# A change to a kernel

A Trainium2 kernel in raw Bass. Each change is traced through the code before it is run; then its result is given, and at the end why.

## The inputs

From the reference program:

~~~python
D_MODEL = 1024
BATCH = 1
SEQ = 256
DEPTH = 1
CHUNK = 64
HG_HEADS = 8
HG_DK = 64
HG_DV = 64
HG_WIDTH = HG_HEADS * HG_DK
CONV_WIDTH = 512
CONV_K = 3
N_BRANCH = 2
PEER_HEADS = 8
PEER_NKEYS = 128
PEER_N = PEER_NKEYS * PEER_NKEYS
PEER_QDIM = 256
PEER_HALF = PEER_QDIM // 2
PEER_TOPK = 16
PEER_BLOCK = 128
EPS = 1e-6
IN_SPLITS = [HG_WIDTH] * 4 + [CONV_WIDTH] * 3 + [N_BRANCH * D_MODEL]
IN_COLS = sum(IN_SPLITS)
DEPTH_2 = 2
HEAD_DIM = 64
SB_HEADS = 8
SB_WIDTH = SB_HEADS * HEAD_DIM
POOL_WINDOWS = (2, 4, 8, 16)
POOL_WIDTH = D_MODEL // 2
POOL_GROUP = POOL_WIDTH // len(POOL_WINDOWS)
EVEN_IN = 3 * SB_WIDTH + POOL_WIDTH
EVEN_MIX = SB_WIDTH + POOL_WIDTH
MOBA_HEADS = D_MODEL // HEAD_DIM
MOBA_WIDTH = MOBA_HEADS * HEAD_DIM
MOBA_BLOCK = 256
MOBA_TOPK = 3
MOBA_QCHUNK = 16
Q_BLOCK = 128
D_FF = 2816
N_EVEN = (DEPTH_2 + 1) // 2
N_ODD = DEPTH_2 // 2
RMS_EPS = 1e-6
_drawn_inputs = setup_inputs
def setup_inputs(seed=0):
    out = dict(first_inputs(seed))
    for name, value in second_inputs(seed + 1).items():
        if name != "x":
            out[name + "_2"] = value
    return out
def setup_inputs(seed=0):
    import zlib
    import numpy as np
    out = dict(_drawn_inputs(seed))
    spreads = {}
    factors = {'hg_lb_logits': 3.942, 'hg_out_norm_g': 3.575, 'norm_ffn_g': 2.842}
    for name, (base, spread) in spreads.items():
        noise = np.random.default_rng([zlib.crc32(name.encode()), seed]).standard_normal(out[name].shape)
        drawn = base * np.exp(spread * noise) if base else spread * noise
        out[name] = __import__('jax').numpy.asarray(drawn.astype(out[name].dtype))
    for name, factor in factors.items():
        out[name] = (out[name] * factor).astype(out[name].dtype)
    return out
~~~

## The kernel

This version passes the check below. Parts that the changes do not touch are left out, as marked.

~~~python
from contextlib import ExitStack
import numpy as np
import concourse.bass as bass
from concourse import mybir
from concourse.alu_op_type import AluOpType as ALU
STOP = None
ACT = mybir.ActivationFunctionType
AX_X = mybir.AxisListType.X
F32 = mybir.dt.float32
F32R = mybir.dt.float32r
U32 = mybir.dt.uint32
BF16 = mybir.dt.bfloat16
P = 128
T = 256
D = 1024
KT = D // P
# ... lines 17 to 30 left out
RING = 4
# ... lines 32 to 34 left out
STREAM = [
    ("w_in", 44), ("branch", 8), ("w_out", 8), ("wquery", 16), ("peer", 2 * NKEYS),
# ... lines 37 to 41 left out
GAINS = ["norm_mix_g", "norm_ffn_g", "norm_final_g", "norm_ffn1_0", "norm_mix_0", "norm_ffn2_0",
# ... lines 43 to 70 left out
    dist1 = np.concatenate([np.broadcast_to(t - s - P, (P, P)), dist0], 1)
    dist = np.concatenate([dist0, dist1], 1).astype(np.float32)
    inv = [1.0 / np.minimum(np.arange(T) + 1, w) for w in WINDOWS]
    inv = np.broadcast_to(np.concatenate(inv).astype(np.float32), (P, 4 * T))
    return np.concatenate([np.eye(P, dtype=np.float32), from_here, past_consts, dist, inv], 1)
# ... lines 76 to 81 stand in the diff
SHUFFLED = {"even_in": 16, "qkv": 16}
EARLY, U_BUFFERS = 20, 4
EARLY_IN_CHOICE = 10
EARLY_AT = {7: 0, 10: 1, 12: 2, 15: 3}
EARLY_AT_END = 3
# ... lines 87 to 91 left out
RAW, W_HI, W_LO = 0, RING * D, 2 * RING * D
H_HI = 3 * RING * D
# ... lines 94 to 103 left out
EARLY_U = H_SCALED - U_BUFFERS * D
# ... lines 105 to 109 left out
def stream_plan():
    names = [n for n, _ in STREAM]
# ... lines 112 to 123 left out
    after = first["peer"] + 2 * NKEYS
    return {name: n - EARLY if n >= after else n for name, n in first.items()}, at - EARLY
def tile_readers(first):
    order = []
    order += ["dve"] * PLAIN + ["act"] * (20 - PLAIN) + ["dve"] * 8 + ["act"] * 16
# ... lines 129 to 136 left out
def build(nc, stream, x_in, cols_in, ones_in, keys_in, wpool_in, mixc_in, attc_in, out):
# ... lines 138 to 143 left out
    for name, n in (("w_in", 44), ("branch", 8), ("w_out", 8), ("wquery", 16), ("even_in", 16),
# ... lines 145 to 163 left out
        return n
    def second_slab(s):
        return first["peer"] + LOOP_STEPS + s
    def slab_of(name, i):
        return first[name] + i
# ... lines 169 to 174 stand in the diff
        return tile[:, 2 * (j % 2) + half, :]
    def pair_buf(c, tt):
        return tile[:, 2 * (c // 2 % 2) + tt, :]
    def reads(engine, j):
        return sum(r == engine for r in readers[:j + 1])
    with ExitStack() as ctx:
        def sb(name, at, shape, dt=F32):
            return nc.alloc_sbuf_tensor_at(name, [P] + shape, dt, offset=BASE + 4 * at)
        def sem(name):
            return ctx.enter_context(nc.semaphore(name))
        raw = sb("raw", RAW, [RING, D])
        w_hi = sb("w_hi", W_HI, [RING, D], F32R)
        w_lo = sb("w_lo", W_LO, [RING, D], F32R)
# ... lines 188 to 211 left out
        A = ARENA + 6656
        x_tokens = sb("x_tokens", A + 17472, [TT, D])
# ... lines 214 to 218 left out
        kk = sb("kk", A, [4, T])
# ... lines 220 to 225 left out
        uu = sb("uu", A + 7168, [4, T + 2])
# ... lines 227 to 231 left out
        S = sb("S", A + 19520, [4, 4, P])
        S_off = sb("S_off", A + 21568, [2, 4, P])
        lbw = sb("lbw", A + 22592, [8, 4])
# ... lines 235 to 242 left out
        h0 = sb("h0", A + 13376, [KT, T])
        x_gained = sb("x_gained", A + 17472, [KT, T])
        orr = sb("orr", ARENA + 5632, [4, T])
        early_u = sb("early_u", EARLY_U, [U_BUFFERS, D])
# ... lines 247 to 288 left out
        bv = sb("bv", A + 4096, [TT, D])
# ... lines 290 to 293 left out
        acc = ctx.enter_context(nc.psum_tensor("acc", [P, KT, T], F32))
        front = ctx.enter_context(nc.psum_tensor("front", [P, 2, 2 * T], F32))
        tile = ctx.enter_context(nc.psum_tensor("tile", [P, 4, T], F32))
        banks = acc[:, :, :].rearrange("p (b a) t -> p b (a t)", b=4)
        fronts = front[:, :, :]
        borrowed = {i: banks[:, i, 0:T] for i in (2, 3)}
        landed = [sem(f"slab_landed{i}") for i in range(RING)]
        hi_ready = sem("slab_hi_ready")
        lo_ready = sem("slab_lo_ready")
# ... lines 303 to 309 stand in the diff
        first_sigmoids = sem("first_forget_sigmoids")
        mixc_landed = sem("mixer_constants_landed")
        keys_in_sem = sem("keys_landed")
        attc_sem = sem("attention_constants_landed")
# ... lines 314 to 354 left out
        lb_diff = sem("lb_diff")
        lb_exp = sem("lb_exp")
# ... lines 357 to 413 left out
        def head_bank(part):
            return banks[:, 2 + part % 2, :].rearrange("p (a t) -> p a t", a=2)
# ... lines 416 to 449 left out
        sum_at[1] = banks[:, 2, 0:T]
# ... lines 451 to 454 left out
        def n_umber(s):
            return (s - LOOP_STEPS) // 4 + 1
        def turned_x(k):
            return tile[:, k, :] if k < 4 else acc[:, k - 4, :]
# ... lines 459 to 468 stand in the diff
            sp.dma_start(mixc[:, :], mixc_in).then_inc(mixc_landed, 16)
            def load(n):
                sp.wait_ge(slab_used if n < RING + PLAIN else lo_ready, n + 1 - RING)
                sp.dma_start(raw[:, n % RING, :], stream[source(n), :, :]).then_inc(landed[n % RING], 16)
            def steady(a, b, shift=0):
                with sp.Fori(a // RING, b // RING) as turn:
                    for s in range(RING):
                        sp.wait_ge(lo_ready, turn * RING + (s + 1 - RING))
                        sp.dma_start(raw[:, s, :], stream[bass.ds(turn * RING + (s + shift), 1), :, :]
                                     .rearrange("a p n -> (a p) n")).then_inc(landed[s], 16)
            def load_early(j):
                if j >= U_BUFFERS:
                    sp.wait_ge(early_used, j + 1 - U_BUFFERS)
                of = first["peer"] + 2 * (LOOP_STEPS + j) - 1
                sp.dma_start(early_u[:, j % U_BUFFERS, :], stream[of, :, :]).then_inc(early_landed[j % U_BUFFERS], 16)
            def bring_back(s):
                if s >= LOOP_STEPS + 4:
                    sp.wait_ge(hid_ready, s - 3)
                sp.dma_start(early_buf(s), early_dram[s - LOOP_STEPS, :, :]).then_inc(early_back[s % 4], 16)
            def store_early(j):
                if j + U_BUFFERS < EARLY:
                    load_early(j + U_BUFFERS)
                sp.wait_ge(early_ready, j + 1)
                sp.dma_start(early_dram[j, :, :], early_out[:, j % 2, :]).then_inc(early_stored[j % 2], 16)
# ... lines 493 to 496 left out
            sp.wait_ge(slab_used, first["branch"] + 1)
# ... lines 498 to 507 left out
            sp.wait_ge(pick_used, T)
# ... lines 509 to 512 left out
            for half in early_stored:
                sp.wait_ge(half, 8 * EARLY)
# ... lines 515 to 533 left out
            for k in range(0, KT, 2):
                sp.wait_ge(result_ready, k // 2 + 1)
                sp.dma_start(out[:, k:k + 2, :],
                             (h32 if STOP is None else x)[:, k:k + 2, :]).then_inc(out_done, 16)
            sp.wait_ge(out_done, 16 * (KT // 2))
        @block.gpsimd
        def _(pool):
# ... lines 541 to 562 left out
        def _(act):
            own = [0]
            def link(ins):
                ins.then_inc(act_own, 1)
                own[0] += 1
                act.wait_ge(act_own, own[0])
            def split_hi(n, turn=None, per=0):
                if turn is None and n >= NSLAB:
                    return
                s = n % RING
                loads = n // RING + 1
                if turn is None:
                    act.wait_ge(landed[s], 16 * loads)
                    if n >= RING:
                        act.wait_ge(slab_used, n + 1 - RING)
                else:
                    act.wait_ge(landed[s], turn * (16 * per // RING) + 16 * loads)
                    act.wait_ge(slab_used, turn * per + (n + 1 - RING))
                nc.scalar.copy(w_hi[:, s, :], raw[:, s, :]).then_inc(hi_ready, 1)
            def root(q):
                act.wait_ge(sums, q + 1)
                if q == 2:
                    nc.scalar.activation(rstd[:, :], sum_at[q], ACT.Sqrt, scale=1.0 / D).then_inc(roots, 1)
# ... lines 586 to 601 left out
            def take(name, i, out, func=ACT.Copy, scale=1.0):
                j = tile_at[name] + i
                act.wait_ge(slab_used, slab_of(name, i) + 1)
                nc.scalar.activation(out, tile_buf(j), func, scale=scale).then_inc(tile_read["act"], 1)
# ... lines 606 to 611 left out
            def mlp(func, n0, steps, fronts_, done, after_first=None, split_two=True):
                per_step = fronts_ + 1
                def step(s, n, turn=None, turns=0):
# ... lines 615 to 633 left out
                    if not closing:
                        split_hi(n + fronts_ - 1 + RING, turn, slt)
# ... lines 636 to 639 left out
                    if closing:
                        split_hi(n - 1 + RING)
                        split_hi(n + RING)
                def last_step(s, n):
# ... lines 644 to 648 left out
                    split_hi(n + RING)
                    act.wait_ge(hid_ready, done + s + 1)
                    nc.scalar.copy(mid_hi[:, k, :], hid[:, k, :]).then_inc(mid_hi_ready, 1)
                    split_hi(n + 1 + RING)
                    split_hi(n + 2 + RING)
                def first_step(n):
                    k = 0
                    if split_two:
                        split_hi(n + RING)
# ... lines 658 to 661 left out
                    if split_two:
                        split_hi(n + 1 + RING)
# ... lines 664 to 672 left out
                if fronts_ == 2:
                    step(1, n)
                    split_hi(n + fronts_ + RING)
# ... lines 676 to 678 left out
                with act.Fori(0, loops) as turn:
                    for c in range(turns):
                        step(begin + c, m + c * per_step, turn, turns)
                        split_hi(m + c * per_step + fronts_ + RING, turn, turns * per_step)
                for s in range(begin + loops * turns, steps):
                    m = n + (s - 1) * per_step
                    if fronts_ == 2 and s == steps - 1:
                        last_step(s, m)
                        continue
                    step(s, m)
# ... lines 689 to 715 stand in the diff
                    take("w_in", i, qq[:, i - 4, :], ACT.Silu)
                elif i < MIX_V:
                    take("w_in", i, hgs[:, i - 8, :], ACT.Silu)
                elif i < MIX_V + 4:
                    if i % 2:
                        take_v("w_in", i - 1, i - MIX_V - 1, vv, False)
                elif i < 20:
                    take("w_in", i, cc[:, i - 16, :])
                elif i >= 28:
# ... lines 725 to 731 stand in the diff
                    nc.scalar.activation(lf[:, :, :], lf[:, :, :], ACT.Ln).then_inc(logf_ready, 1)
                l = (i - FIRST_LEVEL + 1) // 2
                if i >= FIRST_LEVEL - 1 and (i - FIRST_LEVEL) % 2 == 1 and l < 8:
                    act.wait_ge(level_diff, l + 1)
                    nc.scalar.activation(X[:, l % 2, :, :], X[:, l % 2, :, :], ACT.Exp).then_inc(level_exp, 1)
                if i == FIRST_LEVEL + 18:
                    act.wait_ge(tile_read["dve"], reads("dve", tile_at["w_in"] + 27))
# ... lines 739 to 743 left out
                if i == FIRST_LEVEL + 21:
                    act.wait_ge(o_sum, 1)
                    nc.scalar.activation(orr[:, :, :], acc[:, 0:4, :], ACT.Sqrt, scale=1.0 / DH,
# ... lines 747 to 751 left out
            for m in range(8):
                act.wait_ge(slab_used, n + m + 1)
                split_hi(n + m + RING)
# ... lines 755 to 757 left out
            for m in range(8):
                act.wait_ge(slab_used, n + m + 1)
                if m < 7:
                    split_hi(n + m + RING)
            late = n + 7 + RING
            if "peer" in first:
# ... lines 764 to 766 left out
                split_hi(late)
                n = first["wquery"]
                def early_gelu(j):
# ... lines 770 to 772 left out
                    nc.scalar.activation(early_out[:, j % 2, :], banks[:, j % 4, 0:T], ACT.Gelu)\
                        .then_inc(early_ready, 1)
                for i in range(16):
                    take("wquery", i, qT[:, i, :])
                    if i == 1:
                        root(1)
                        split_hi(n + RING)
# ... lines 780 to 783 left out
                    if i >= 1:
                        split_hi(n + i + RING)
# ... lines 786 to 790 left out
                nc.scalar.activation(gts[:, :, :, :], gts[:, :, :, :], ACT.Exp).then_inc(gate_exp, 1)
# ... lines 792 to 810 left out
                for turn in range(T // 16):
                    if turn == EARLY - EARLY_IN_CHOICE + 1:
                        for half in early_stored:
                            act.wait_ge(half, 8 * EARLY)
# ... lines 815 to 836 left out
            def turn_x():
                eps = cols[:, COL["eps"]:COL["eps"] + 1]
                nc.scalar.activation(token_rms[:, 0:1], eps, ACT.Sqrt)
                for tt in range(TT):
                    act.wait_ge(bank_done, 2 * tt + 1)
                    nc.scalar.copy(x_tokens[:, tt, 0:D // 2], banks[:, 2 * tt, :]).then_inc(x_tokens_by_act, 1)
# ... lines 843 to 846 left out
                def x_pair(pair):
# ... lines 848 to 858 left out
            for kind, i in layer_stages():
# ... lines 860 to 884 left out
                elif kind == "even":
# ... lines 886 to 896 left out
                    def stick_exp(g):
                        a, b = 4 * g, 4 * g + 4
                        act.wait_ge(stick_w, b)
                        nc.scalar.activation(az[:, a:b, :], az[:, a:b, :], ACT.Exp).then_inc(stick_e, 1)
# ... lines 901 to 994 left out
            else:
# ... lines 996 to 1003 left out
                nc.scalar.activation(final_rms.rearrange("p (a b) -> p a b", b=1), tile[:, 0:TT + 1:2, 0:1], ACT.Sqrt,
                                     scale=1.0 / D, bias=eps).then_inc(roots, 1)
# ... lines 1006 to 1011 left out
        def _(dve):
            own = [0]
            def link(ins):
                ins.then_inc(dve_own, 1)
                own[0] += 1
                dve.wait_ge(dve_own, own[0])
            def split_lo(n, turn=None, per=0):
                if turn is None and n >= NSLAB:
                    return
                s = n % RING
                dve.wait_ge(hi_ready, n + 1 if turn is None else turn * per + (n + 1))
                nc.vector.tensor_tensor(w_lo[:, s, :], raw[:, s, :], w_hi[:, s, :].bitcast(F32),
                                        ALU.subtract).then_inc(lo_ready, 1)
            def col(name, i=0):
                return cols[:, COL[name] + i:COL[name] + i + 1]
# ... lines 1027 to 1034 left out
            def inverse_rms(q, *slabs):
                add_squares(q)
                for slab in slabs:
                    split_lo(slab)
                dve.wait_ge(roots, q + 1)
                nc.vector.reciprocal(rstd[:, :], rstd[:, :]).then_inc(rstd_ready, 1)
                dve.wait_ge(rstd_ready, q + 1)
# ... lines 1042 to 1057 left out
            def take(name, i, out, scale=None):
                j = tile_at[name] + i
                dve.wait_ge(slab_used, slab_of(name, i) + 1)
                if scale is None:
                    ins = nc.vector.tensor_tensor(out, tile_buf(j), rstd[:, :], ALU.mult)
                else:
                    ins = nc.vector.scalar_tensor_tensor(out, tile_buf(j), scale, rstd[:, :], ALU.mult,
                                                         ALU.mult)
                ins.then_inc(tile_read["dve"], 1)
# ... lines 1067 to 1070 left out
            def mlp(n0, steps, fronts_, done, after_first=None, split_two=True):
                per_step = fronts_ + 1
                def step(s, n, turn=None, turns=0):
# ... lines 1074 to 1082 left out
                    if fronts_ == 2:
# ... lines 1084 to 1086 left out
                        if s >= 2:
                            wait(lows_out, wides(done) + s - 1)
                            nc.vector.tensor_tensor(to, fronts[:, :, 0:T], to, ALU.add).then_inc(parts_added, 1)
# ... lines 1090 to 1093 left out
                    else:
                        wait(lows_out, s + 1)
                        nc.vector.tensor_tensor(scaled[:, k, 0:T], fronts[:, k, 0:T], scaled[:, k, 0:T],
                                                ALU.add).then_inc(parts_added, 1)
# ... lines 1098 to 1117 left out
                def last_step(s, n):
# ... lines 1119 to 1121 left out
                    nc.vector.tensor_tensor(scaled[:, k, 0:T], fronts[:, 0, 0:T], scaled[:, k, 0:T],
                                            ALU.add).then_inc(parts_added, 1)
# ... lines 1124 to 1127 left out
                    link(nc.vector.tensor_tensor(scaled[:, k, T:2 * T], scaled[:, k, 0:T], rstd[:, :], ALU.mult))
# ... lines 1129 to 1132 left out
                    split_lo(n + RING)
# ... lines 1134 to 1136 left out
                    split_lo(n + 1 + RING)
                def first_step(n):
# ... lines 1139 to 1148 left out
                    if split_two:
                        split_lo(n + RING)
# ... lines 1151 to 1153 left out
                    if split_two:
                        split_lo(n + 1 + RING)
# ... lines 1156 to 1164 left out
                if fronts_ == 2:
                    step(1, n)
                    split_lo(n + fronts_ + RING)
# ... lines 1168 to 1170 left out
                with dve.Fori(0, loops) as turn:
                    for c in range(turns):
                        step(begin + c, m + c * per_step, turn, turns)
                        split_lo(m + c * per_step + fronts_ + RING, turn, turns * per_step)
                for s in range(begin + loops * turns, steps):
# ... lines 1176 to 1180 left out
                    if fronts_ == 2 or s != steps - 2:
                        split_lo(m + fronts_ + RING)
            def add_tile(name, m):
                j = tile_at[name] + m
                dve.wait_ge(slab_used, slab_of(name, m) + 1)
# ... lines 1186 to 1206 stand in the diff
                                        h_hi[:, k:k + 2, :].bitcast(F32), ALU.subtract).then_inc(nh_lo, 2)
            for k in range(0, KT, 2):
                scale_x("norm_mix_g", h32, h32_ready, [k, k + 1])
# ... lines 1210 to 1227 stand in the diff
                return v[:, :, 0, :], v[:, :, 1, :]
            seq = LEVELS + [128]
            def level_prepare(l):
                m = seq[l]
# ... lines 1232 to 1240 left out
                elif m == CHUNK:
# ... lines 1242 to 1246 left out
                else:
                    ends = bb[:, :, CHUNK - 1:T:CHUNK]
                    link(nc.vector.tensor_tensor(dec[:, :, 0:1], ends[:, :, 0:1], ends[:, :, 1:2], ALU.add))
                    for c, op, a, b in ((2, None, None, None),
                                        (3, ALU.add, None, ends[:, :, 2:3]),
# ... lines 1252 to 1257 left out
                        elif b is not None:
# ... lines 1259 to 1262 left out
            def level_operands(l):
# ... lines 1264 to 1268 left out
                k_lo = halves(kk[:, :, :], m)[0]
                nc.vector.tensor_tensor(x_up, x_up, q_up, ALU.mult)
                nc.vector.tensor_tensor(x_lo, x_lo, k_lo, ALU.mult).then_inc(level_ready, 1)
            def level_pick(l):
                if l == len(seq) - 1:
                    dve.wait_ge(level_done, 4 * l + 6)
                    nc.vector.tensor_copy(S_off[:, :, :, :],
                                          banks[:, 2:4, :].rearrange("p b (a t) -> p b a t", a=4))\
                        .then_inc(level_read, 1)
                    return
                for b in range(4):
                    dve.wait_ge(level_done, 4 * (l + 1) + b + 1)
                    if l < 0:
                        nc.vector.copy_predicated(
                            S[:, b, :, :], ident.bitcast(U32).unsqueeze(1).broadcast_to([P, 4, P]),
                            banks[:, b, :].rearrange("p (a t) -> p a t", a=4)).then_inc(level_read, 1)
# ... lines 1285 to 1288 left out
                    mask = upper(level_mask[m].bitcast(U32), 1).broadcast_to([P, 4, P // (2 * m), m])
                    nc.vector.copy_predicated(upper(S[:, b, :, :].rearrange("p a t -> p (a t)"), 4), mask,
                                              upper(banks[:, b, :], 4)).then_inc(level_read, 1)
            n = first["w_in"]
# ... lines 1293 to 1298 stand in the diff
                    link(ins)
                    ins = nc.vector.tensor_scalar(kk[:, i, :], lf[:, i, :], -1.0, 1.0, ALU.mult, ALU.add)
                    if i == 3:
                        ins.then_inc(forget_ready, 1)
                elif i < 8:
# ... lines 1304 to 1306 left out
                elif 20 <= i < 24:
# ... lines 1308 to 1310 left out
                    nc.vector.tensor_tensor(uu[:, c, 2:T + 2], tile_buf(j0 + i), cc[:, c, :],
                                            ALU.mult).then_inc(tile_read["dve"], 1)
                elif 24 <= i < 28:
# ... lines 1314 to 1324 left out
                if 20 <= i < 24:
                    c = i - 20
                    dve.wait_ge(tile_read["dve"], reads("dve", j0 + i))
                    link(nc.vector.tensor_scalar(conv[:, c, :], uu[:, c, 0:T], col("conv", c), None, ALU.mult))
                    for tap in (1, 2):
                        link(nc.vector.scalar_tensor_tensor(conv[:, c, :], uu[:, c, tap:tap + T],
                                                            col("conv", 4 * tap + c), conv[:, c, :],
                                                            ALU.mult, ALU.add))
                if i == FIRST_LEVEL - 1:
                    dve.wait_ge(mixc_landed, 16)
                    nc.vector.tensor_copy(eye[:, :], ident).then_inc(eye_ready, 1)
                    dve.wait_ge(logf_ready, 1)
                    for a in range(4):
                        ins = nc.vector.tensor_tensor_scan(bb[:, a, :], chunk_mask, lf[:, a, :], 0.0,
# ... lines 1339 to 1345 stand in the diff
                if i == FIRST_LEVEL + 19:
                    y_low(1, 4, 8)
                if FIRST_LEVEL + 21 <= i < FIRST_LEVEL + 25:
                    dve.wait_ge(o_root, 1)
                    a = i - FIRST_LEVEL - 21
                    link(nc.vector.reciprocal(orr[:, a, :], orr[:, a, :]))
                if i == FIRST_LEVEL + 25:
                    link(nc.vector.tensor_tensor(orr[:, :, :], fronts.rearrange("p b (a t) -> p (b a) t", a=2),
                                                 orr[:, :, :], ALU.mult))
                if i == FIRST_LEVEL + 26:
                    for a in range(4):
                        ins = nc.vector.scalar_tensor_tensor(y32[:, a, :], orr[:, a, :], col("out_g", a),
# ... lines 1358 to 1363 left out
            for m in range(8):
# ... lines 1365 to 1370 left out
                nc.vector.tensor_tensor(h32[:, m, :], h32[:, m, :], sq[:, m, :], ALU.add)\
                    .then_inc(merged_ready, 1)
                if m < 7:
                    split_lo(n + m + RING)
# ... lines 1375 to 1377 left out
            split_lo(n + 7 + RING)
            n = first["w_out"]
            for m in range(8):
                add_tile("w_out", m)
                if m < 7:
                    split_lo(n + m + RING)
            late = n + 7 + RING
            if "peer" in first:
                operand_lo(1, "norm_ffn_g")
                add_squares(1)
                split_lo(late)
# ... lines 1389 to 1441 left out
                for i in range(16):
# ... lines 1443 to 1447 left out
                    if i == 1:
                        dve.wait_ge(roots, 2)
                        nc.vector.reciprocal(rstd[:, :], rstd[:, :]).then_inc(rstd_ready, 1)
# ... lines 1451 to 1558 left out
            for at, (kind, i) in enumerate(stages):
# ... lines 1560 to 1582 left out
                elif kind == "even":
# ... lines 1584 to 1588 left out
                    def stick_L_of(g):
                        a, b = 4 * g, 4 * g + 4
                        dve.wait_ge(ln_ready, g + 1)
                        nc.vector.scalar_tensor_tensor(asp[:, a:b, :], az[:, a:b, :], 0.0, asp[:, a:b, :],
                                                       ALU.max, ALU.add).then_inc(stick_L, 1)
                    def stick_logs(g):
                        for h in range(4 * g, 4 * g + 4):
                            dve.wait_ge(later_done, h + 1)
                            nc.vector.tensor_tensor(az[:, h, :], banks[:, h % 4, 0:3 * P], az[:, h, :],
                                                    ALU.add).then_inc(stick_w, 1)
# ... lines 1599 to 1656 left out
                else:
# ... lines 1658 to 1678 left out
                    for i in range(24):
                        if i == 4:
                            r_columns(3)
                        if i < V_SLABS and i % 2 == 0:
                            take("qkv", i, bq[:, i // 2, :], SCALE)
                        elif i < V_SLABS:
                            take("qkv", i, bk[:, i // 2, :])
# ... lines 1686 to 1689 left out
                        if i < 22:
                            split_lo(n + i + RING)
# ... lines 1692 to 1696 left out
                        elif i == 21:
# ... lines 1698 to 1700 left out
                    split_lo(n + 22 + RING)
                    split_lo(n + 23 + RING)
                    ys += 4
                    n = first["w_o"]
                    for m in range(8):
# ... lines 1706 to 1708 left out
                        if m < 7:
                            split_lo(n + m + RING)
                    late = n + 7 + RING
            if late is not None:
                split_lo(late)
            if STOP in ("mix", "even", "odd"):
                dve.wait_ge(tile_read["dve"], len([r for r in readers if r == "dve"]))
            elif STOP is not None:
                dve.wait_ge(x_ready, x_pairs if STOP != "peer" else 4)
            if STOP is None:
                for k in range(4):
                    wait_x(dve, q, k)
                    ins = nc.vector.tensor_scalar(x_gained[:, k, :], x[:, k, :], col("norm_final", k), None, ALU.mult)
                link(ins)
                dve.wait_ge(roots, q + 1)
                link(nc.vector.reciprocal(final_rms[:, :], final_rms[:, :]))
# ... lines 1725 to 1737 left out
        def _(pe):
            def mm(out, lhsT, rhs, start, stop, **kw):
                return nc.tensor.matmul(out, lhsT, rhs, start=start, stop=stop, **kw)
            def wait_slab(n, turn=None, per=0):
                pe.wait_ge(lo_ready, n + 1 if turn is None else turn * per + (n + 1))
            def three(out, s, c, r_hi, r_lo, start, stop, **kw):
                hi, lo = w_hi[:, s, c:c + P], w_lo[:, s, c:c + P]
                mm(out, hi, r_hi, start, False, **kw)
                mm(out, hi, r_lo, False, False, **kw)
                return mm(out, lo, r_hi, False, stop, **kw)
            def free_tile(j):
# ... lines 1749 to 1755 stand in the diff
                    if name in first and 4 <= j - tile_at[name] < 6:
                        before = 4
                if j >= before:
                    r = readers[j - before]
                    pe.wait_ge(tile_read[r], reads(r, j - before))
            def wide(bank, slot):
                for k in range(KT):
                    mm(bank, w_hi[:, slot, k * P:(k + 1) * P], h_parts[:, :, k, :], k == 0, False,
                       skip_group_check=True)
                for k in range(KT):
                    ins = mm(bank[:, 0:T], w_lo[:, slot, k * P:(k + 1) * P], h_hi[:, k, :], False, k == KT - 1,
# ... lines 1767 to 1784 left out
            def first_two(outs, n, q_, together):
                wait_slab(n + 1)
                for k in range(KT):
                    pe.wait_ge(nh_hi, 8 * q_ + k + 1)
                    for f, out in enumerate(outs):
                        s, c = (n + f) % RING, k * P
                        mm(out, w_hi[:, s, c:c + P], h_hi[:, k, :], k == 0 and not (f and together), False,
                           skip_group_check=True)
                        mm(out, w_lo[:, s, c:c + P], h_hi[:, k, :], False, False, skip_group_check=True)
                for f, out in enumerate(outs):
                    for k in range(KT):
                        if f == 0:
                            pe.wait_ge(nh_lo, 8 * q_ + k + 1)
                        ins = mm(out, w_hi[:, (n + f) % RING, k * P:(k + 1) * P], h_lo[:, k, :], False,
                                 k == KT - 1, skip_group_check=True)
                    ins.then_inc(slab_used, 1)
            def project_tokens(name, i, c, n, hi, lo):
# ... lines 1802 to 1805 left out
                elif c >= 4:
# ... lines 1807 to 1810 left out
                for tt in range(TT):
                    o = pair_buf(c, tt)
                    for k in range(KT):
                        a, b = hi[:, k, tt * P:(tt + 1) * P], lo[:, k, tt * P:(tt + 1) * P]
                        w = [part[:, s:s + 2, k * P:(k + 1) * P] for part in (w_hi, w_lo)]
                        mm(o, a, w[0], k == 0, False)
                        mm(o, b, w[0], False, False)
                        ins = mm(o, a, w[1], False, k == KT - 1)
                ins.then_inc(slab_used, 2)
            def norm(q):
# ... lines 1821 to 1829 left out
                mm(sum_at[q], ones, sq[:, 0, :], True, True).then_inc(sums, 1)
# ... lines 1831 to 1839 left out
            def mlp(n0, steps, fronts_, done, seeded, banks_done, q=None, more=0, late_sum=False):
# ... lines 1841 to 1904 left out
                if q == 2:
                    for tt in range(TT):
                        pe.wait_ge(token_diag_ready, tt + 1)
                        ins = mm(tile[:, 2, tt * P:(tt + 1) * P], ones, final_diag[:, tt, :], True, True)
# ... lines 1909 to 1940 left out
            def level_scores(l):
# ... lines 1942 to 1946 left out
                for tt in range(TT):
# ... lines 1948 to 1951 left out
                    for h in range(HEADS):
                        if l < 0:
                            a, b = head(kk, h, tt), head(qq, h, tt)
# ... lines 1955 to 1957 left out
                        ins = mm(banks[:, 2 * tt + h % 2, (h // 2) * P:(h // 2 + 1) * P], a, b, True, True)
                        if h >= HEADS - 2:
                            ins.then_inc(level_done, 1)
            def outputs(v, pair, to, scores):
                heads = (2 * pair, 2 * pair + 1)
                for c, tt, cols_, start, stop in ((0, 0, slice(0, P), True, True),
                                                  (1, 0, slice(P, T), True, False),
                                                  (2, 1, slice(P, T), False, True)):
                    for h in heads:
                        p = DH * (h % 2)
                        ins = mm(to[p:p + DH, cols_], v[:, tt, h * DH:(h + 1) * DH], scores(h)[c], start, stop)
# ... lines 1969 to 1985 stand in the diff
                elif i not in (MIX_V + 1, MIX_V + 3):
                    project("w_in", i, n + i, h_hi, h_lo, 0 if i == PLAIN else None)
                l = (i - FIRST_LEVEL) // 2 - 1
                if i >= FIRST_LEVEL and (i - FIRST_LEVEL) % 2 == 0 and l < 8:
                    level_scores(l)
                if i == FIRST_LEVEL + 18:
                    pe.wait_ge(level_read, 33)
                    pe.wait_ge(tile_read["act"], reads("act", tile_at["w_in"] + MIX_V + 3))
                    for pair in range(HEADS // 2):
                        ins = outputs(vv, pair, fr[:, pair, :],
                                      lambda h: (S[:, h % 2, h // 2, :], S_off[:, h % 2, h // 2, :],
                                                 S[:, 2 + h % 2, h // 2, :]))
                    ins.then_inc(o_done, 1)
                if i == FIRST_LEVEL + 20:
                    pe.wait_ge(o_sq, 1)
                    pe.wait_ge(mixc_landed, 16)
                    for b in range(2):
                        ins = mm(banks[:, b, :], head_ones,
# ... lines 2004 to 2007 left out
            for m in range(8):
# ... lines 2009 to 2011 left out
                for half in range(2):
                    for k in range(4):
                        kk_ = 4 * half + k
                        ins = three(tile_buf(j, half), (n + m) % RING, kk_ * P, y_hi[:, kk_, :],
# ... lines 2016 to 2020 left out
            if "peer" in first:
                def seed_x(m):
# ... lines 2023 to 2026 left out
                    for tt in range(TT):
                        ins = mm(banks[:, 2 * tt + m // 4, m % 4 * P:(m % 4 + 1) * P],
# ... lines 2029 to 2031 left out
                def early_scores(j, ks):
# ... lines 2033 to 2040 left out
                    for k in ks:
                        ins = mm(banks[:, j % 4, 0:T], early_u[:, j % U_BUFFERS, k * P:(k + 1) * P], h_scaled[:, k, :],
# ... lines 2043 to 2097 left out
                def weights(b, c, k):
# ... lines 2099 to 2102 left out
                    mm(o, pick_rows(b, 0)[:, k, :], pick_rows(b, 1)[:, k, :], True, True).then_inc(pick_used, 1)
# ... lines 2104 to 2136 left out
            for kind, i in layer_stages():
# ... lines 2138 to 2142 left out
                elif kind == "even":
# ... lines 2144 to 2193 left out
                    for g in range(4):
                        pe.wait_ge(stick_w, HEADS - 3 + g)
                        pe.wait_ge(pooled_ready, g + 1)
                        mm(banks[:, g, 0:T], wpool[:, g, :], pooled[:, g, :], True, True).then_inc(pool_done, 1)
# ... lines 2198 to 2209 left out
                else:
                    def head_scores(pair):
# ... lines 2212 to 2214 left out
                        for part in range(2):
                            for h in (2 * pair, 2 * pair + 1):
# ... lines 2217 to 2221 left out
                                else:
                                    mm(banks[:, h % 2, P:3 * P], q_[:, P:T], k_, True, True).then_inc(sc_done, 1)
# ... lines 2224 to 2288 left out
def slabs(inputs):
    w_in = inputs["w_in"][0]
# ... lines 2291 to 2298 left out
    pair = np.stack([u[1:], v[:-1]], 1).reshape(2 * (P - 1), P, D)
# ... lines 2300 to 2347 left out
~~~

## The check

Each version is built for the chip and then run in the instruction-level simulator with its race detector on. The run must end, and the outputs must be finite and agree with the reference within bounds. A version can fail by a data race, a semaphore race, a deadlock, NaN or inf, wrong values, a read of memory that it has not written, or a refusal by the build. The simulator fills memory that was never written with NaN and refuses most reads of bytes that still belong to an earlier tile. The race detector takes semaphore waits and drains, with what follows from them, as order. Queue order serves between TensorE's matmuls and transposes, except in the row-tile case below; on another engine it does not order a compute instruction's write after an earlier compute instruction's read, whatever the distance. It also counts as data races, when nothing orders them, two engines on one PSUM bank and 32-partition quadrant, reads included; two matmuls from different row tiles of one tiling mode into one bank and quadrant; and two Pool instructions in which different Q7 cores both read or both write the same 16 partitions, the cores being counted from each operand's start partition. A wait on an engine's compute instruction covers its earlier compute instructions. Most reads of SBUF or PSUM bytes last written under another tensor's name are refused, padding included.

## Change 1, to the kernel above

~~~diff
--- before.py
+++ after.py
@@ -76,6 +76,7 @@
 PLAIN = 4
 FIRST_LEVEL = 13
 MIX_V = 12
+WARM = 5
 STICK_AFTER = {3: 0, 5: 1, 7: 2, 8: 3}
 POOL_SLABS, EVEN_V = 8, 12
 V_SLABS = 16
@@ -169,6 +170,8 @@
     def wides(done):
         return LOOP_STEPS + (done - NKEYS) // FT * (FT - 2)
     def tile_buf(j, half=0):
+        if 2 <= j < PLAIN:
+            return acc[:, 2 * (j - 2), :]
         for name in ("even_in", "qkv"):
             if name in first and 2 <= j - tile_at[name] < 4:
                 return borrowed[j - tile_at[name]]
@@ -303,7 +306,9 @@
         slab_used = sem("slab_used")
         pool_done = sem("pool_products_done")
         tile_read = {"act": sem("tile_read_by_act"), "dve": sem("tile_read_by_dve")}
-        x_landed = [sem(f"x_half{i}_landed") for i in range(2)]
+        x_landed = [sem(f"x_pair{i}_landed") for i in range(KT // 2)]
+        first_half_landed = sem("half_of_first_slab_landed")
+        zeros_ready = sem("zeros_for_first_products")
         small_in = sem("lanes_landed")
         cols_landed = sem("columns_landed")
         h0_by = {"act": sem("x_times_gain_by_act"), "dve": sem("x_times_gain_by_dve")}
@@ -459,10 +464,13 @@
         @block.sync
         def _(sp):
             sp.dma_start(cols[:, :], cols_in).then_inc(cols_landed, 16)
-            for half in range(2):
-                a, b = half * KT // 2, (half + 1) * KT // 2
-                sp.dma_start(x[:, a:b, :], x_in[:, a:b, :]).then_inc(x_landed[half], 16)
-            sp.dma_start(raw[:, 0, :], stream[0, :, :]).then_inc(landed[0], 16)
+            for pair in range(KT // 2):
+                k = 2 * pair
+                sp.dma_start(x[:, k:k + 2, :], x_in[:, k:k + 2, :]).then_inc(x_landed[pair], 16)
+                if pair == 0:
+                    sp.dma_start(raw[:, 0, 0:D // 2], stream[0, :, 0:D // 2]).then_inc(first_half_landed, 16)
+                elif pair == 2:
+                    sp.dma_start(raw[:, 0, D // 2:], stream[0, :, D // 2:]).then_inc(landed[0], 16)
             sp.dma_start(lane[:, :, :], ones_in).then_inc(small_in, 16)
             for s in range(1, RING):
                 sp.dma_start(raw[:, s, :], stream[s, :, :]).then_inc(landed[s], 16)
@@ -689,27 +697,34 @@
                     if fronts_ == 2 or s != steps - 2:
                         split_hi(m + fronts_ + RING)
             act.sem_inc(hi_ready, PLAIN)
+            act.wait_ge(lb_diff, 1)
+            nc.scalar.activation(lbw[:, 3:5, :], lbw[:, 1:3, :], ACT.Exp).then_inc(lb_exp, 1)
             act.wait_ge(cols_landed, 16)
             nc.scalar.activation(rstd[:, 0:1], cols[:, COL["eps"]:COL["eps"] + 1], ACT.Sqrt)
             for half in range(2):
-                act.wait_ge(x_landed[half], 16)
+                act.wait_ge(x_landed[2 * half], 16)
                 for k in (4 * half, 4 * half + 1):
                     g = COL["norm_mix_g"] + k
                     nc.scalar.activation(h0[:, k, :], x[:, k, :], ACT.Copy, scale=cols[:, g:g + 1])\
                         .then_inc(h0_by["act"], 1)
                 if half == 0:
+                    act.wait_ge(x_landed[1], 16)
                     nc.scalar.activation(sq[:, 0:KT // 2, :], x[:, 0:KT // 2, :], ACT.Square).then_inc(squares, 2)
+            act.wait_ge(x_landed[3], 16)
             nc.scalar.activation(sq[:, KT // 2:, :], x[:, KT // 2:, :], ACT.Square).then_inc(squares_last, 1)
             root(0)
             split_hi(4)
             for k in range(0, KT, 2):
                 act.wait_ge(h32_ready, k // 2 + 1)
                 nc.scalar.copy(h_hi[:, k:k + 2, :], h32[:, k:k + 2, :]).then_inc(nh_hi, 2)
-            act.wait_ge(lb_diff, 1)
-            nc.scalar.activation(lbw[:, 3:5, :], lbw[:, 1:3, :], ACT.Exp).then_inc(lb_exp, 1)
+                if k == 0:
+                    split_hi(5)
+            split_hi(6)
             n = first["w_in"]
             for i in range(44):
                 if i < PLAIN:
+                    if i == 3:
+                        split_hi(n + i + RING)
                     act.wait_ge(tile_read["dve"], i + 1)
                     nc.scalar.activation(kk[:, i, :], kk[:, i, :], ACT.Sigmoid).then_inc(first_sigmoids, 1)
                 elif i < 8:
@@ -725,7 +740,7 @@
                     take("w_in", i, sg[:, i - 28, :], ACT.Sigmoid)
                 else:
                     act.wait_ge(slab_used, n + i + 1)
-                if i:
+                if i >= PLAIN:
                     split_hi(n + i + RING)
                 if i == FIRST_LEVEL - 2:
                     act.wait_ge(forget_ready, 1)
@@ -1186,21 +1201,29 @@
                 nc.vector.tensor_tensor(x[:, m, :], tile_buf(j), x[:, m, :], ALU.add)\
                     .then_inc(tile_read["dve"], 1)
             dve.sem_inc(lo_ready, PLAIN)
+            nc.vector.memset(S[:, 0, :, :], 0.0).then_inc(zeros_ready, 1)
+            nc.vector.memset(S[:, 1:4, :, :], 0.0)
+            nc.vector.memset(uu[:, :, 0:2], 0.0)
             dve.wait_ge(cols_landed, 16)
-            for half in range(2):
-                dve.wait_ge(x_landed[half], 16)
-                for k in (4 * half + 2, 4 * half + 3):
-                    nc.vector.tensor_scalar(h0[:, k, :], x[:, k, :], col("norm_mix_g", k), None, ALU.mult)\
-                        .then_inc(h0_by["dve"], 1)
             link(nc.vector.tensor_tensor(lbw[:, 0, :], cols[:, COL["lb0"]:COL["lb0"] + 4],
                                          cols[:, COL["lb1"]:COL["lb1"] + 4], ALU.max))
             nc.vector.tensor_tensor(lbw[:, 1, :], cols[:, COL["lb0"]:COL["lb0"] + 4], lbw[:, 0, :],
                                     ALU.subtract)
             nc.vector.tensor_tensor(lbw[:, 2, :], cols[:, COL["lb1"]:COL["lb1"] + 4], lbw[:, 0, :],
                                     ALU.subtract).then_inc(lb_diff, 1)
-            nc.vector.memset(uu[:, :, 0:2], 0.0)
-            inverse_rms(0)
-            take("w_in", 0, kk[:, 0, :])
+            dve.wait_ge(lb_exp, 1)
+            link(nc.vector.tensor_tensor(lbw[:, 5, :], lbw[:, 3, :], lbw[:, 4, :], ALU.add))
+            link(nc.vector.reciprocal(lbw[:, 5, :], lbw[:, 5, :]))
+            link(nc.vector.tensor_tensor(lbw[:, 6, :], lbw[:, 3, :], lbw[:, 5, :], ALU.mult))
+            link(nc.vector.tensor_scalar(lbw[:, 7, :], lbw[:, 6, :], -1.0, 1.0, ALU.mult, ALU.add))
+            for half in range(2):
+                dve.wait_ge(x_landed[2 * half + 1], 16)
+                for k in (4 * half + 2, 4 * half + 3):
+                    nc.vector.tensor_scalar(h0[:, k, :], x[:, k, :], col("norm_mix_g", k), None, ALU.mult)\
+                        .then_inc(h0_by["dve"], 1)
+            for half in range(2):
+                dve.wait_ge(x_landed[2 * half], 16)
+            inverse_rms(0, 4)
             def h_low(k):
                 dve.wait_ge(nh_hi, k + 2)
                 nc.vector.tensor_tensor(h_lo[:, k:k + 2, :], h32[:, k:k + 2, :],
@@ -1210,18 +1233,14 @@
                 if k >= 2:
                     h_low(k - 2)
                 if k == 0:
-                    take("w_in", 1, kk[:, 1, :])
+                    take("w_in", 0, kk[:, 0, :])
             h_low(KT - 2)
-            split_lo(4)
+            take("w_in", 1, kk[:, 1, :])
+            split_lo(5)
             take("w_in", 2, kk[:, 2, :])
             take("w_in", 3, kk[:, 3, :])
-            nc.vector.memset(S[:, :, :, :], 0.0)
+            split_lo(6)
             dve.wait_ge(small_in, 16)
-            dve.wait_ge(lb_exp, 1)
-            link(nc.vector.tensor_tensor(lbw[:, 5, :], lbw[:, 3, :], lbw[:, 4, :], ALU.add))
-            link(nc.vector.reciprocal(lbw[:, 5, :], lbw[:, 5, :]))
-            link(nc.vector.tensor_tensor(lbw[:, 6, :], lbw[:, 3, :], lbw[:, 5, :], ALU.mult))
-            link(nc.vector.tensor_scalar(lbw[:, 7, :], lbw[:, 6, :], -1.0, 1.0, ALU.mult, ALU.add))
             def halves(ap, m):
                 flat = ap.rearrange("p a t -> p (a t)")
                 v = flat.rearrange("p (n h m) -> p n h m", h=2, m=m)
@@ -1293,6 +1312,8 @@
             j0 = tile_at["w_in"]
             for i in range(44):
                 if i < PLAIN:
+                    if i == 3:
+                        split_lo(n + i + RING)
                     dve.wait_ge(first_sigmoids, i + 1)
                     ins = nc.vector.tensor_scalar(lf[:, i, :], kk[:, i, :], lbw[:, 7, i:i + 1],
                                                   lbw[:, 6, i:i + 1], ALU.mult, ALU.add)
@@ -1339,7 +1360,7 @@
                                                            ALU.mult, ALU.add)
                     link(ins)
                     level_prepare(0)
-                if i:
+                if i >= PLAIN:
                     split_lo(n + i + RING)
                 if i == FIRST_LEVEL + 17:
                     level_pick(7)
@@ -1749,7 +1770,9 @@
                 if j == tile_at["w_in"] + MIX_V + 4:
                     pe.wait_ge(tile_read["act"], reads("act", j - 3))
                     return
-                before = 2
+                if j < PLAIN:
+                    return
+                before = 4 if j < PLAIN + 2 else 2
                 for name in ("even_in", "qkv"):
                     if name in first and 2 <= j - tile_at[name] < 4:
                         return
@@ -1969,17 +1992,22 @@
                 return ins
             fr = fronts.rearrange("p b (a t) -> p (b a) t", a=2)
             n = first["w_in"]
+            pe.wait_ge(zeros_ready, 1)
+            for _ in range(WARM):
+                mm(banks[:, 3, 0:T], S[:, 0, 0, :], S[:, 0, 0:2, :].rearrange("p a t -> p (a t)"), True, True)
             for i in range(44):
                 if i in (MIX_V, MIX_V + 2):
                     project_tokens("w_in", i, i - MIX_V, n + i, h_hi, h_lo)
                 elif i < PLAIN:
                     free_tile(i)
-                    pe.wait_ge(landed[i], 16)
+                    pe.wait_ge(landed[i] if i else first_half_landed, 16)
                     for k in range(KT):
+                        if i == 0 and k == KT // 2:
+                            pe.wait_ge(landed[i], 16)
                         if i == 0:
                             pe.wait_ge(h0_by["dve" if k & 2 else "act"], k // 4 * 2 + k % 2 + 1)
                         ins = mm(tile_buf(i), raw[:, i, k * P:(k + 1) * P], h0[:, k, :], k == 0, k == KT - 1)
-                        if i == 1 and k == 1:
+                        if i == 2 and k == 0:
                             pe.wait_ge(small_in, 16)
                             norm(0)
                     ins.then_inc(slab_used, 1)
~~~

### Trace

1. The hunks in order.
 - New constant `WARM = 5`.
 - `tile_buf(j)` returns `acc[:, 2 * (j - 2), :]` for j = 2, 3.
 - `x_landed` grows from 2 semaphores to 4; `first_half_landed` and `zeros_ready` are added.
 - SP loads x in four pairs and `raw[:, 0, :]` in two halves.
 - ACT moves the `lb_diff`/`lb_exp` exponential to the front, waits per pair, and places `split_hi(5)`, `(6)` and `(7)` earlier.
 - DVE moves the memsets of `S` and `uu` and the `lbw` chain to the front, and reorders `take` 0..3 and `split_lo` 4..7.
 - `free_tile` returns for j < 4 and uses `before = 4` for j = 4, 5.
 - PE gains five warm products into `banks[:, 3, 0:T]`, a split wait for slab 0, and runs `norm(0)` at i = 2, k = 0.

2. x loads. Pair p carries k = 2p, 2p+1. ACT scales k = 0, 1 after `x_landed[0]` and k = 4, 5 after `x_landed[2]`. Its first square reads k 0..3 after pairs 0 and 1, its second reads k 4..7 after `act.wait_ge(x_landed[3], 16)`. DVE scales k = 2, 3 after pair 1 and 6, 7 after pair 3, then waits for pairs 0 and 2 before `inverse_rms` and `scale_x`. Every printed reader is covered. PE's `h0_by` counts also hold: k = 2, 3, 6, 7 give DVE counts 1, 2, 3, 4, the issue order.

3. Slab 0 in halves. PE's first four products read raw columns 0..511 after `first_half_landed`; at k = 4 it waits for `landed[0]`, which covers columns 512..1023. Does `landed[0]` keep its count? Only the second half increments it, by 16, so load(4) brings it to 32, and `split_hi(4)` asks 16 * 2 = 32. Can load(4) satisfy PE's wait for 16 early? Load(4) waits for `slab_used` 1, which follows the last product of i = 0. No semaphore race. Load(4) overwriting the first half is ordered by that wait too.

4. Warm products. `S[:, 0, 0, :]` is [P, 128] and `S[:, 0, 0:2, :]` flattens to 256 columns: SBUF fp32 operands, with a 1 KiB output in one PSUM bank. `pe.wait_ge(zeros_ready, 1)` covers the memset of `S[:, 0, :, :]`, the only part read, so no NaN enters. Later DVE writes to S come in `level_pick(-1)`, after `level_done`, a PE increment following these reads. The other memset, `S[:, 1:4]`, and the one of `uu` are followed by many `link` waits on DVE before their next use. The printed offsets put S at A + 19520 to 21568, apart from `h0`, which ends at A + 15424; of the printed tensors none used at the start lies there. Some allocations are left out.

5. New tile places. `acc` holds 256 fp32 per index, so indices 0 and 2 are banks 0 and 1; warm uses bank 3; tiles 0 and 1 are the two banks of `tile`. All four first slabs therefore have separate banks, and `free_tile` needs no wait for them. At j = 4 the buffer is `tile[:, 0]`, last used by j = 0: `before = 4` waits for DVE count 1. At j = 5 it waits for 2. At j = 6 `before = 2` waits for ACT's read of 4. No tile is overwritten unread.

6. Can acc banks 0 and 1 be rewritten before DVE takes 2 and 3 finish? The first later printed use is `level_scores(-1)` at i = 13, which reads `head(kk, ...)`. The values of kk come from DVE instructions after `take` 3, and a wait for them would cover the takes. The waits inside `level_scores` are left out, so this closes on the data dependency: kk cannot be used correctly without it.

7. `norm(0)` now sits inside the open group of i = 2 in acc bank 0, after its `start`. If `sum_at[0]` lay in that bank, its `start=True` would clear the written bits, as the Trainium skill's PSUM page describes. The definition of `sum_at[0]` is left out; only `sum_at[1] = banks[:, 2, 0:T]` is printed. The old placement shows it was not in the bank of tile 1, and nothing printed puts it in acc bank 0 or 1. If it is in `front`, in bank 2 or 3, or in tile 0's bank, the group is untouched; tile 0's bank is next written at i = 4 after `take` 0, which follows the root. This stays a residual risk, not a finding.

8. Startup for deadlock. DVE clears S, computes `lb_diff`, then waits for `lb_exp`. ACT waits for `lb_diff` first of all and answers. Neither wait depends on x. The later `lbw` steps are each linked, and `lbw[:, 6]` and `[:, 7]` are ready before the loop reads them. ACT reads `lbw[1]` and `[2]`: `lb_diff` sits on the later write, and a wait covers earlier instructions.

9. Now `inverse_rms(0, 4)`. DVE adds the squares, then `split_lo(4)` waits for `hi_ready` 5. ACT delivers that after `root(0)`, which needs `sums` 1. PE delivers `sums` at i = 2, needing `landed[2]`, `small_in` and the added squares, which DVE issued before `split_lo(4)`. SP issues load(4) after `slab_used` 1. No cycle.

10. The next counts. ACT copies `h_hi` pair 0 (`nh_hi` 2), then `split_hi(5)` needs `slab_used` 2 and `landed[1]` 32; pairs 2..6 follow, then `split_hi(6)` needs `slab_used` 3. PE runs i = 0..3 without any take, so both come. DVE's `h_low(6)` needs `nh_hi` 8, reached after `split_hi(5)`. `take` 1, `split_lo(5)` (hi 6), takes 2 and 3 (`slab_used` 3, 4), `split_lo(6)` (hi 7) follow in order.

11. Slab 7. ACT issues sigmoids 0..2, then `split_hi(7)` at i = 3, giving `hi_ready` 8, then sigmoid 3. DVE at i = 3 runs `split_lo(7)` for 8, then waits for `first_sigmoids` 4. Both loops resume with slab 8 at i = 4, since `if i >= PLAIN` guards `n + i + RING`. Each slab 4..44+ is split once and in order, so `lo_ready` n + 1 still means slab n. Load(8) waits for `lo_ready` 5, so raw slot 0 has been read by both splitters.

12. Does PE's freer run expose `h0`? DVE writes lf only after `take` 3, which waits for `slab_used` 4, the end of the `h0` products. ACT's first `take` waits for `slab_used` 5. kk at A to A + 1024 does not meet `h0` at A + 13376. PE reads of acc and tile banks against DVE takes are on different banks: takes 2 and 3 read acc while PE writes `tile`.

13. Weighing. No fault follows from the printed lines. The riskiest new access is `tile_buf(2)`/`(3)` in acc without a free wait; it is closed by separate banks 0 and 1, warm products confined to bank 3, and `before = 4 if j < PLAIN + 2 else 2` for the reuse of tiles 0 and 1. Residual doubt sits with the unseen place of `sum_at[0]` and the unseen allocations beside S. The forecast is a pass.

Verdict before the run: it passes the check (chance of passing: 82 in 100).

### Result

The version passed the check.

## Why change 1 passed

A near version failed with a data race:

~~~text
PsumBankConflict: PSUM bank conflict (core 0): DVE READ(tile) and the earlier PE WRITE(tile) both use PSUM bank 6, partitions 0-31, and nothing orders them: the earlier instruction is PE instruction #30 and engine DVE is only synchronized with PE instructions through #23.
Prior Instruction I-6201 :  PE Matmult out=[dt.float32@tile_set+256:[[1024, 128], [1, 256]]] in=[dt.float32@h0_97_set+1792:[[2048, 128], [1, 256]], dt.float32@raw_49_set+2944:[[4096, 128], [1, 128]]] start_tensor_calc=False stop_tensor_calc=True tile_size=(128, 128) tile_position=(0, 0)  update:S[slab_used]++1
[cut]
~~~

From that version to this one:

~~~diff
--- before.py
+++ after.py
@@ -172,5 +172,5 @@
     def tile_buf(j, half=0):
         if 2 <= j < PLAIN:
-            return tile[:, 2 * (j % 2) + 1, :]
+            return acc[:, 2 * (j - 2), :]
         for name in ("even_in", "qkv"):
             if name in first and 2 <= j - tile_at[name] < 4:
~~~

The riskiest place is where slabs 2 and 3 accumulate while DVE still reads tiles 0 and 1.

`tile` comes after four banks of `acc` and two of `front`, so `tile[:, 0:2]` is bank 6 and `tile[:, 2:4]` is bank 7. The near version put slab 2 in `tile[:, 1, :]`, beside slab 0's `tile[:, 0, :]`. The message names the PE write `tile_set+256` with `h0_97_set+1792` and `raw_49_set+2944`: slab 2, k = 7.

Counting from 1, five warm products, eight for slab 0, eight for slab 1, slab 2's k = 0 and the norm product make #23. DVE reaches that through the root. The remaining seven products end at #30, unordered with a DVE read, likely take 0 of slab 0.

`return acc[:, 2 * (j - 2), :]` moves slabs 2 and 3 to banks 0 and 1. The next slab in bank 6 is slab 4, where `before = 4 if j < PLAIN + 2 else 2` waits for DVE's read of tile 0.

The rule is in the Trainium skill's PSUM page: two engines may not touch one bank and 32-partition quadrant at once, even at different addresses. The near message applies it. The chip was not run.

The trace in hindsight. The forecast was right. Step 5 decided it: the first four slabs have separate banks, 6, 7, 0 and 1, and slabs 4 and 5 wait for DVE counts 1 and 2.

Step 12 is false in "PE reads of acc and tile banks": PE only writes PSUM, and its reads here are SBUF operands. The bank separation it draws still holds.

Steps 6 and 7 rested on left-out lines: the waits inside `level_scores` and the place of `sum_at[0]`. Step 4 left some allocations unseen. The pass settles these doubts for the simulator, without showing the hidden lines.

To carry over. When a change lets matmuls run ahead of the readers of earlier PSUM tiles, map each tile to its 2 KiB bank and check that no new write shares a bank and quadrant with a read that nothing orders, even at disjoint columns.
